# A change to a kernel

A Trainium2 kernel in raw Bass. Each change is traced through the code before it is run; then its result is given, and at the end why.

## The inputs

From the reference program:

~~~python
D_MODEL = 1024
BATCH = 1
SEQ = 512
DEPTH = 2
GRID_W = 64
CTX_LEN = 256
EPS = 1e-6
F_GROUPS = 4
F_GROUP_DIM = D_MODEL // 16
F_WIDTH = F_GROUPS * F_GROUP_DIM
M_HEADS = 4
M_HEAD_DIM = 3 * D_MODEL // 32
M_WIDTH = M_HEADS * M_HEAD_DIM
M_CHUNK = 64
K_CONV = 5
A_HEADS = 4
A_NOPE = 64
A_ROPE = 32
A_V = 3 * D_MODEL // 32
A_WIDTH = A_HEADS * A_V
Q_LORA = D_MODEL // 4
KV_LORA = D_MODEL // 8
Q_BLOCK = 128
ROPE_THETA = 10000.0
MLP_HIDDEN = 4 * D_MODEL
IN_WIDTHS = (F_WIDTH, M_WIDTH, M_WIDTH, M_WIDTH, M_WIDTH, 4 * M_HEADS, Q_LORA, KV_LORA, A_ROPE)
IN_WIDTH = F_WIDTH + 4 * M_WIDTH + 4 * M_HEADS + Q_LORA + KV_LORA + A_ROPE
MIX_WIDTH = F_WIDTH + M_WIDTH + A_WIDTH
HEAD_DIM = 64
A_Q_HEADS = 8
A_KV_HEADS = 2
B_GROUPS = ((128, 1), (512, 4), (2048, 16))
B_HEADS = 4
N_B = len(B_GROUPS)
D_FF = 4 * D_MODEL
A_Q_W = A_Q_HEADS * HEAD_DIM
A_KV_W = A_KV_HEADS * HEAD_DIM
B_W = B_HEADS * HEAD_DIM
IN_W = sum(IN_SIZES)
_drawn_inputs = setup_inputs
def setup_inputs(seed=0):
    out = dict(first_inputs(seed))
    for name, value in second_inputs(seed + 1).items():
        if name != "x":
            out[name + "_2"] = value
    return out
def setup_inputs(seed=0):
    import zlib
    import numpy as np
    out = dict(_drawn_inputs(seed))
    spreads = {}
    factors = {'g_norm1': 8.0,
     'g_norm2': 4.667,
     'g_mlstm': 8.0,
     'g_q_norm': 8.0,
     'g_kv_norm': 8.0,
     'g_final': 3.007,
     'g_mix_2': 4.308,
     'q_norm_a_2': 8.0,
     'k_norm_a_2': 8.0,
     'q_norm_b_2': 8.0,
     'k_norm_b_2': 8.0}
    for name, (base, spread) in spreads.items():
        noise = np.random.default_rng([zlib.crc32(name.encode()), seed]).standard_normal(out[name].shape)
        drawn = base * np.exp(spread * noise) if base else spread * noise
        out[name] = __import__('jax').numpy.asarray(drawn.astype(out[name].dtype))
    for name, factor in factors.items():
        out[name] = (out[name] * factor).astype(out[name].dtype)
    return out
~~~

## The kernel

This version passes the check below. Parts that the changes do not touch are left out, as marked.

~~~python
from contextlib import ExitStack, contextmanager
import concourse.bass as bass
from concourse import mybir
P = 128
D = 1024
KC = D // P
S = 512
C = 256
T_ALL = S + C
NT = S // P
NTC = T_ALL // P
EPS = 1e-6
MH, MD = 4, 96
NOPE, ROPE, AV = 64, 32, 96
# ... lines 15 to 18 left out
PAIR_COLS = 1024
QS, KS, VS = 96, 64, 96
HEADW = 2 * QS * 2 + KS + VS
PCOLS = 128
NEG = -1e30
# ... lines 24 to 30 stand in the diff
F32R = mybir.dt.float32r
ALU = mybir.AluOpType
ACT = mybir.ActivationFunctionType
AX = mybir.AxisListType
class Tally:
# ... lines 36 to 40 left out
        for i, per in self.frames:
# ... lines 42 to 44 left out
    def next(self, key, k=1):
        self.count[key] = self.count.get(key, 0) + k
        return self._value(key)
    def now(self, key, more=0):
        return self._value(key) + more
    @contextmanager
    def loop(self, n, name):
        where = (self.name, *self.path, name)
        per = self.per_pass.get(where, {})
        start = dict(self.count)
        tile = self.tile
        with self.e.Fori(0, n) as i:
            self.frames.append((i, per))
            self.path = (*self.path, name)
            yield i
            self.path = self.path[:-1]
            self.frames.pop()
        assert (self.tile - tile) % 2 == 0, where
        step = {k: v - start.get(k, 0) for k, v in self.count.items() if v != start.get(k, 0)}
        assert per in ({}, step), where
        self.per_pass[where] = step
        for k, v in step.items():
            self.count[k] += (n - 1) * v
def segments(n):
    return [(0, S)] if n == S else [(0, S), (S, n)]
def program(nc, io, per_pass):
    with ExitStack() as ctx:
        def sb(name, shape, dt=F32):
            return ctx.enter_context(nc.sbuf_tensor(name, shape, dt))
        def sem(name):
            return ctx.enter_context(nc.semaphore(name))
        x = sb("x", [P, KC, T_ALL])
        h_hi = sb("h_hi", [P, KC, T_ALL], F32R)
        h_lo = sb("h_lo", [P, KC, T_ALL], F32R)
        u_hi = sb("u_hi", [P, 4, T_ALL], F32R)
        u_lo = sb("u_lo", [P, 4, T_ALL], F32R)
        w_hi = [sb(f"w_hi{i}", [P, TILE], F32R) for i in range(2)]
        w_lo = [sb(f"w_lo{i}", [P, TILE], F32R) for i in range(2)]
        raw = [sb(f"raw{i}", [P, TILE]) for i in range(2)]
        arena = sb("arena", [P, ARENA])
        ident = sb("ident", [P, P])
# ... lines 86 to 91 stand in the diff
        eps = sb("eps", [P, 1])
        small = sb("small", [P, 80])
        pp = [ctx.enter_context(nc.psum_tensor(f"pair{i}", [P, PAIR_COLS], F32)) for i in range(4)]
        H32, U32 = h_hi[:].bitcast(F32), u_hi[:].bitcast(F32)
        def six(v):
            return v.rearrange("p a b -> p (a b)").rearrange("p (a b) -> p a b", b=S)
        u6_hi, u6_lo, U632 = six(u_hi[:]), six(u_lo[:]), six(U32)
        def area(off, *shape, parts=P):
            n = 1
            for s in shape:
                n *= s
            assert off + n <= ARENA, (off, shape)
            v = arena[0:parts, off:off + n]
            if len(shape) == 2:
                v = v.rearrange("p (a b) -> p a b", b=shape[1])
            if len(shape) == 3:
                v = v.rearrange("p (a b c) -> p a b c", b=shape[1], c=shape[2])
            return v
# ... lines 110 to 112 left out
        tile_used = sem("tile_used")
        job_act = sem("job_for_act")
        job_dve = sem("job_for_dve")
        pair_free = [sem(f"pair_free{i}") for i in range(4)]
        phase = sem("phase_done")
        phase_seen = sem("phase_seen")
# ... lines 119 to 121 left out
        const_in = {n: sem(f"const_in_{n}") for n in ("start", "fourier", "mla", "gqa", "dilated", "prm")}
        mod_in = [sem(f"mod_in{i}") for i in range(MOD_FIRST)]
        mod_used = sem("mod_used")
        act_dve = sem("act_dve")
        act_pool = sem("act_pool")
        act_pe = sem("act_pe")
        dve_act = sem("dve_act")
        dve_pe = sem("dve_pe")
# ... lines 130 to 149 left out
        x_in = sem("x_in")
        x_done = sem("x_chunk_final")
        h_ready = sem("h_chunk_ready")
        t_even = sem("x_scaled_even")
        mod_folded = sem("mod_folded")
        mod_first = [area(i * KC * 256, KC, 256) for i in range(MOD_FIRST)]
# ... lines 156 to 162 stand in the diff
        n_r = area(3 * T_ALL, T_ALL)
        n_t = [area((4 + i) * T_ALL, T_ALL) for i in range(2)]
        n_f = [area((6 + i) * T_ALL, T_ALL) for i in range(2)]
        m_r = [area((8 + i) * T_ALL, T_ALL) for i in range(2)]
# ... lines 167 to 187 left out
        W0 = D0 + 4 * T_ALL
        wgt = [[area(W0 + (d * 2 + i) * T_ALL, T_ALL) for i in range(2)] for d in range(2)]
        ce = [area(D0 + i * 772, 772, parts=MD) for i in range(2)]
        nms = [area(D0 + 2 * 772 + i * T_ALL, T_ALL, parts=36) for i in range(2)]
        HH0 = W0 + 8
        hh0 = area(HH0, NTC, MD)
        hh1 = area(HH0 + 576, NTC, MD)
# ... lines 195 to 200 stand in the diff
        a_acc = area(3840, T_ALL)
        a_r = area(4608, T_ALL)
        a_cos = area(5376, S, parts=96)
        a_sin = area(5888, S, parts=96)
        a_hw = area(6400, HEADW)
        a_qt = area(6944, T_ALL, parts=96)
        a_kt = area(7712, T_ALL, parts=96)
        a_t1 = area(8480, S, parts=96)
        a_t2 = area(8992, S, parts=96)
# ... lines 210 to 241 left out
        def head_units(n_q, q, k, v, scale, dv, chunks_ctx, p, pt, y):
            out = []
            for i in range(n_q):
                ctx_q = i >= NT
# ... lines 246 to 252 left out
        def pair_units(kind):
            out = []
            for u in range(2 * NT):
# ... lines 256 to 261 left out
                else:
# ... lines 263 to 266 left out
                    col = 128 * pr + 64 * hh
# ... lines 268 to 296 left out
        def decay_parts(j, d, ctx_q):
            cols, diag = spans(j, d, ctx_q)
            out = []
            for lo, hi in cols:
                if diag is None or not lo <= diag < hi:
                    out.append((negm_b[d], lo, hi))
                    continue
# ... lines 304 to 306 left out
                if diag + P < hi:
                    out.append((negm_b[d], diag + P, hi))
            return out
        S_PAIR = (1, 0, 1, 0, 1, 0)
# ... lines 311 to 324 stand in the diff
                    sp.wait_ge(w_lo_done, t.next(w_lo_done))
                    sp.dma_start(raw[slot][:], io["wt"][i * 2 + slot]).then_inc(raw_in[slot], 16)
            for slot in range(2):
                sp.wait_ge(raw_in[slot], 16 * (n_tiles // 2))
            sp.wait_ge(phase, N_PHASES * 4)
            sp.dma_start(io["out"], x[:, :, 0:S]).then_inc(out_done, 16)
            sp.wait_ge(out_done, 16)
        @block.tensor
        def _(pe):
            t = Tally(pe, "pe", per_pass)
            pe.sem_inc(tile_used, 2)
            pe.sem_inc(mod_used, MOD_FIRST)
            pe.sem_inc(pv_done, 2)
            def barrier():
                pe.drain().then_inc(phase, 1)
                pe.wait_ge(phase, t.next(phase, 4))
                pe.sem_inc(phase_seen, 1)
            def take_pair(p):
                pe.wait_ge(pair_free[p], t.next(pair_free[p]))
            def pair_read(p):
                pe.wait_ge(pair_free[p], t.now(pair_free[p], 1))
            def tile():
                slot = t.tile % 2
                t.tile += 1
                pe.wait_ge(w_lo_done, t.next("w_pe") + 2)
                return w_hi[slot], w_lo[slot]
            def passes(w, r):
                return ((w[0], r[0]), (w[0], r[1]), (w[1], r[0]))
            def feature_job(w, kc, rows, c0, m, width, rhs, n, p, signal, k_wait=None):
                take_pair(p)
                for k in range(kc):
                    if k_wait:
                        k_wait(k)
                    for i, (a, b) in enumerate(passes(w, rhs)):
                        for lo, hi in segments(n):
                            mm = pe.matmul(pp[p][0:m, lo:hi], a[0:rows, k * width + c0:k * width + c0 + m],
                                           b[0:rows, k, lo:hi], start=(k == 0 and i == 0),
                                           stop=(k == kc - 1 and i == 2))
                mm.then_inc(signal, 1)
            def plain_job(p, parts, signal):
                take_pair(p)
                for out, a, b, first, last in parts:
                    mm = pe.matmul(out, a, b, start=first, stop=last)
                mm.then_inc(signal, 1)
            U, H = (u_hi, u_lo), (h_hi, h_lo)
            def token_job(w, c0, m, width, toks, p, signal):
                take_pair(p)
                for at, tok in toks:
                    for k in range(KC):
                        for i, (a, b) in enumerate(passes(H, w)):
# ... lines 375 to 382 stand in the diff
                        out = pp[3][:, bass.ds(i * (4 * tiles) + (S + s * 4 + c * 2 + v), 3 - vectors)]
                        mm = pe.matmul(out, sums[:, v, c * P:(c + 1) * P], ones[:, 0:3 - vectors], start=True, stop=True)
# ... lines 385 to 403 stand in the diff
                plain_job(0, [(pp[0][:, a:b], ones[:], n_acc[:, a:b], True, True) for a, b in segments(n)], job_act)
            def h_wait(k):
                pe.wait_ge(h_ready, t.next(h_ready))
            def out_proj(kc, rows, n, tiles, per_tile, c_wide):
                j = 0
                for _ in range(tiles):
# ... lines 410 to 417 left out
            def mlp_group(n, layer, i, first_group):
# ... lines 419 to 428 left out
                if layer < 3:
                    for s in range(MOD_RING):
                        pe.wait_ge(mod_folded, t.next(mod_folded) + MOD_RING)
# ... lines 432 to 437 left out
            def fourier(n):
# ... lines 439 to 444 left out
                pe.wait_ge(const_in["fourier"], t.next("fourier", 16))
# ... lines 446 to 452 left out
                for c in range(2):
                    cols = [slice(c * 256 + a * P, c * 256 + (a + 1) * P) for a in range(2)]
                    parts = [(pp[c][:, 0:S], f_v[:, i, cols[a]], f_c[:, a, i, :], i + a == 0, i == NT - 1 and a == 1)
# ... lines 456 to 461 left out
            def mlstm(n):
                ctx_q = n > S
# ... lines 464 to 472 left out
                pe.wait_ge(dve_pe, t.next(dve_pe))
                for p, src in ((0, gi), (1, ga)):
                    take_pair(p)
                    for i in range(NTC):
                        mm = pe.transpose(pp[p][:, i * 36:(i + 1) * 36], src[:, i * P:(i + 1) * P], ident[0:36, 0:36])
                    mm.then_inc(job_dve if p == 0 else job_act, 1)
# ... lines 479 to 483 left out
                def turn_output():
                    pe.wait_ge(dve_pe, t.next(dve_pe))
                    take_pair(1)
                    for i in range(n // P):
                        mm = pe.transpose(pp[1][0:MD, i * P:(i + 1) * P], hh0[:, i, :], ident[:])
                    mm.then_inc(job_dve, 1)
                project()
                for h in range(MH):
                    for d in range(2):
                        pe.wait_ge(dve_pe, t.next(dve_pe))
                        plain_job(1 - d, [(pp[1 - d][:, a:b], ones[0:36, :], nms[d][:, a:b], True, True)
                                          for a, b in segments(T_ALL)], job_act)
                    if h + 1 < MH:
                        project()
                    if h:
# ... lines 499 to 504 stand in the diff
                        key = slice(258 + j * P, 258 + (j + 1) * P) if j < NT else slice((j - NT) * P, (j - NT + 1) * P)
                        parts = [(pp[p][:, 0:S], co[1][:, key], co[0][:, 258:258 + S], True, True)]
                        if j >= NT and ctx_q:
                            parts.append((pp[p][:, S:T_ALL], co[1][:, key], co[0][:, 0:C], True, True))
                        plain_job(p, parts, job_dve)
                    scores(0)
                    for j in range(NTC):
# ... lines 512 to 515 left out
                        for d in range(2):
                            pe.wait_ge(weighted, t.next(weighted))
                            for lo, hi in spans(j, d, ctx_q)[0]:
                                for at in range(lo, hi, P):
                                    i = at // P
                                    col = i * 97 if i < NT else S + (i - NT) * 97
                                    first = j == i == 0 or j == i == NT
                                    mm = pe.matmul(pp[2 + d][:, col:col + 97], wgt[d][j % 2][:, at:at + P],
                                                   va[:, j, h, :], start=first, stop=j == NTC - 1,
                                                   skip_group_check=True)
                            if d == 1:
                                mm.then_inc(pv_done, 1)
                turn_output()
                pe.wait_ge(dve_pe, t.next(dve_pe))
                out_proj(MH, MD, n, 2, 4, 512)
            def attend(units):
                m = len(units)
                for k in steps(units):
                    if k < m:
# ... lines 535 to 537 left out
                        for a, b, lo, hi in u["s"]:
                            mm = pe.matmul(pp[p][:, lo:hi], a, b, start=True, stop=True)
                        mm.then_inc(job_dve, 1)
                    if 0 <= k - 2 < m:
                        pe.wait_ge(probs_sb, t.next(probs_sb))
                    if 0 <= k - 1 < m:
                        u = units[k - 1]
                        pair_read((k - 1) % 2)
                        for c, _ in u["v"]:
                            mm = pe.transpose(pp[2][:, c:c + P], u["p"][:, c:c + P], ident[:])
                        mm.then_inc(probs_t, 1)
                    if 0 <= k - 3 < m:
                        u = units[k - 3]
                        pe.wait_ge(y_done, t.next(y_done))
                        if u["yt"]:
                            width, col = u["yt"]
                            if col == 0:
                                pe.wait_ge(yt_free, t.next(yt_free))
                            mm = pe.transpose(pp[3][0:width, S + col:S + col + P], u["y"][:, 0:width], ident[:])
                            if u["end"]:
                                mm.then_inc(job_act, 1)
                    if 0 <= k - 2 < m:
                        u = units[k - 2]
                        for i, (c, v) in enumerate(u["v"]):
                            mm = pe.matmul(pp[3][:, 0:u["dv"]], u["pt"][:, c:c + P], v,
# ... lines 563 to 644 left out
            def gates():
# ... lines 646 to 651 left out
                for _ in range(4):
                    w = tile()
                    for c in range(2):
                        take_pair(c)
                        for out, ks in ((0, range(4)), (S, range(4, 6))):
                            for k in ks:
                                for i, (a, b) in enumerate(passes(w, (u6_hi, u6_lo))):
                                    mm = pe.matmul(pp[c][:, out:out + S], a[:, k * 256 + c * P:k * 256 + (c + 1) * P],
# ... lines 660 to 687 left out
        def _(act):
            t = Tally(act, "act", per_pass)
            for p in range(4):
                act.sem_inc(pair_free[p], 1)
            def barrier():
                act.drain().then_inc(phase, 1)
                act.wait_ge(phase, t.next(phase, 4))
                act.sem_inc(phase_seen, 1)
            def finish(ins, *signals):
                ins.then_inc(own_act, 1)
                act.wait_ge(own_act, t.next(own_act))
                for s in signals:
                    act.sem_inc(s, 1)
            def split():
                slot = t.tile % 2
                t.tile += 1
                act.wait_ge(raw_in[slot], t.next(raw_in[slot], 16))
                act.wait_ge(tile_used, t.next("split"))
                act.activation(w_hi[slot][:], raw[slot][:], ACT.Copy).then_inc(w_hi_done, 1)
            def job(last=False):
                if last:
                    act.wait_ge(tile_used, t.now("split", 1))
                else:
                    act.wait_ge(job_act, t.next(job_act))
            def rsqrt_mean(out, psum, width, p, to=act_dve):
                finish(act.activation(out, psum, ACT.Ln, bias=eps[0:out.shape[0], 0:1], scale=1.0 / width),
                       *([pair_free[p]] if p is not None else []))
                act.activation(out, out, ACT.Exp, scale=-0.5).then_inc(to, 1)
            def load_mod(layer, slots, i, s):
                act.dma_start(slots[s].rearrange("p a b -> p (a b)"),
                              io["modw"][i * len(slots) + (layer * MODT + s)]).then_inc(mod_in[s], 16)
            def first_mod():
# ... lines 720 to 731 stand in the diff
                act.activation(n_sq[j % 2][:, 0:n], x[:, j, 0:n], ACT.Square).then_inc(act_dve, 1)
            def norm(n, which=None, fresh=False, early=None):
                if fresh:
                    for j in range(KC):
# ... lines 736 to 739 left out
                job()
                if which is None:
# ... lines 742 to 745 left out
                for j in range(KC):
# ... lines 747 to 750 left out
                    for s, (a, b) in enumerate(segments(n)):
                        ins = act.activation(h_hi[:, j, a:b], n_t[j % 2][:, a:b], ACT.Identity,
                                             bias=mod[:, 24 * which + j, s:s + 1], scale=gain[:, which, j, s:s + 1])
                    ins.then_inc(act_dve, 1)
# ... lines 755 to 796 left out
            def mlstm(n):
                ctx_q = n > S
# ... lines 799 to 810 left out
                for v in range(2):
                    split()
                    for i in range(3):
# ... lines 814 to 816 left out
                        act.activation(va[:, 2 * i:2 * i + 2, 2 * v:2 * v + 2, 0:MD], src, ACT.Copy)\
                           .then_inc(pair_free[p], 1)
                job()
                act.activation(emc.rearrange("p a b -> p (a b)"), pp[1][:, 0:NTC * 36], ACT.Exp).then_inc(pair_free[1], 1)
# ... lines 821 to 832 left out
                def output(h):
                    act.wait_ge(dve_act, t.next(dve_act))
                    act.activation(u_hi[0:MD, h, 0:n], yf[:, 0:n], ACT.Copy).then_inc(act_dve, 1)
                project()
                for h in range(MH):
# ... lines 838 to 846 left out
                    if h + 1 < MH:
                        project()
                    act.wait_ge(dve_act, t.next(dve_act))
                    if h:
                        output(h - 1)
# ... lines 852 to 857 stand in the diff
                            act.wait_ge(pool_act, t.next(pool_act))
                        else:
                            act.wait_ge(decay_free, free)
                        for d in range(2):
                            row = 32 * d + h
                            for src, lo, hi in decay_parts(j, d, ctx_q):
                                ins = act.activation(dec[d][j % 2][:, lo:hi], src[:, lo:hi], ACT.Exp,
                                                     bias=ac[:, j, row:row + 1])
                            ins.then_inc(act_dve, 1)
# ... lines 867 to 870 left out
            def attend(units, dest):
                m = len(units)
                for k in steps(units):
                    if 0 <= k - 4 < m and units[k - 4]["end"]:
                        job()
                        psum, hi, _, _ = dest(k - 4)
                        act.activation(hi, psum, ACT.Copy).then_inc(act_dve, 1)
                    if k < m:
# ... lines 879 to 881 left out
                        act.activation(u["p"][:, u["lo"]:u["hi"]], src[:, u["lo"]:u["hi"]], ACT.Exp,
                                       bias=nbc[:, k % 8:k % 8 + 1], scale=u["scale"],
                                       accum_out=rsc[:, k % 8:k % 8 + 1]).then_inc(pair_free[k % 2], 1)
# ... lines 885 to 889 left out
            def mla(n, layer):
                barrier()
                act.dma_start(arena[0:96, 5376:6400], io["mrope"]).then_inc(const_in["mla"], 16)
                act.dma_start(a_hw, io["headw"][layer * MH]).then_inc(head_w, 16)
# ... lines 894 to 936 left out
            def gqa():
                act.dma_start(arena[:, 0:B0], io["brope"][0]).then_inc(const_in["gqa"], 16)
                rope_chunks(1, 1, PKA, False)
                for i in range(2):
                    job(last=i == 1)
                    act.activation(g_va[:, 2 * i:2 * i + 2, :].rearrange("p a b -> p (a b)"), pp[i][:, 0:256], ACT.Copy)\
                       .then_inc(pair_free[i], 1)
# ... lines 944 to 946 left out
            def dilated():
                barrier()
                act.dma_start(arena[:, 0:B0], io["brope"][1]).then_inc(const_in["dilated"], 16)
                act.dma_start(d_mask.rearrange("p a b -> p (a b)"), io["mask"]).then_inc(const_in["dilated"], 16)
                for g in range(3):
                    split()
                    for i in range(2):
                        job(last=i == 1)
                        act.activation(d_v[:, g, 2 * i:2 * i + 2, :].rearrange("p a b -> p (a b)"), pp[i][:, 0:S],
                                       ACT.Copy).then_inc(pair_free[i], 1)
# ... lines 957 to 959 left out
            def gates():
# ... lines 961 to 968 left out
                for i in range(4):
                    split()
                    for c in range(2):
                        act.wait_ge(dve_act, t.next(dve_act))
                        act.activation(h_hi[:, 2 * i + c, 0:S], mx_f[2 * c], ACT.Copy).then_inc(act_dve, 1)
                barrier()
                for i in range(4):
                    split()
                    square(2 * i, S)
                    square(2 * i + 1, S)
# ... lines 979 to 985 stand in the diff
            for layer in range(2):
                n = T_ALL if layer == 0 else S
                norm(T_ALL, 0, fresh=layer == 0, early=fourier_constants)
                fourier(n)
# ... lines 990 to 1003 left out
        def _(dve):
            t = Tally(dve, "dve", per_pass)
            dve.sem_inc(w_lo_done, 2)
            dve.sem_inc(sq_free, 2)
            dve.sem_inc(decay_free, 2)
            dve.sem_inc(num_free, 1)
            dve.sem_inc(yt_free, 1)
            dve.sem_inc(rope_done, 2)
            dve.sem_inc(mod_folded, MOD_RING)
            def barrier():
                dve.drain().then_inc(phase, 1)
                dve.wait_ge(phase, t.next(phase, 4))
                dve.sem_inc(phase_seen, 1)
            def finish(ins, *signals):
                ins.then_inc(own_dve, 1)
                dve.wait_ge(own_dve, t.next(own_dve))
                for s in signals:
                    dve.sem_inc(s, 1)
            def split():
                slot = t.tile % 2
                t.tile += 1
                t.next("split")
                dve.wait_ge(w_hi_done, t.next(w_hi_done))
                dve.tensor_tensor(w_lo[slot][:], raw[slot][:], w_hi[slot][:].bitcast(F32), ALU.subtract)\
                   .then_inc(w_lo_done, 1)
            def job(last=False):
                if last:
                    dve.wait_ge(tile_used, t.now("split", 1))
                else:
                    dve.wait_ge(job_dve, t.next(job_dve))
            def heard(k=1):
                dve.wait_ge(act_dve, t.next(act_dve, k))
            def residual(j, n, p, which, squares=False):
                for s, (a, b) in enumerate(segments(n)):
                    ins = dve.scalar_tensor_tensor(x[:, j, a:b], pp[p][:, a:b], mod[:, 16 + 24 * which + j, s:s + 1],
                                                   x[:, j, a:b], ALU.mult, ALU.add)
                if not squares:
                    ins.then_inc(pair_free[p], 1)
# ... lines 1042 to 1047 left out
            def add_square(j, n):
                heard()
                if j == 0:
                    ins = dve.tensor_copy(n_acc[:, 0:n], n_sq[0][:, 0:n])
                else:
                    ins = dve.tensor_tensor(n_acc[:, 0:n], n_acc[:, 0:n], n_sq[j % 2][:, 0:n], ALU.add)
# ... lines 1054 to 1062 left out
            def fold(layer, s, w, sums, vectors, signal):
                dve.wait_ge(mod_in[s], t.next(mod_in[s], 16))
                dve.sem_inc(phase_seen, 1)
                for k in range(KC):
                    for v in range(vectors):
                        out, c = sums[:, v, :], cact[:, layer, k, v:v + 1]
                        if k == 0:
                            ins = dve.tensor_scalar(out, w[:, k, :], c, None, ALU.mult)
                        else:
                            ins = dve.scalar_tensor_tensor(out, w[:, k, :], c, out, ALU.mult, ALU.add)
                    finish(ins, *([signal] if k == KC - 1 else []))
            def first_mod():
                heard()
# ... lines 1076 to 1095 stand in the diff
                        if which == 0 and t.count.get("first", 0) == 0:
                            dve.sem_inc(x_done, 1)
                        add_square(j, n)
                    t.count["first"] = 1
                barrier()
                heard()
                if which is None:
                    for j in range(KC):
                        finish(dve.scalar_tensor_tensor(x[:, j, 0:n], x[:, j, 0:n], gfin[:, j:j + 1], n_r[:, 0:n],
                                                        ALU.mult, ALU.mult), x_done)
# ... lines 1106 to 1109 left out
                for j in range(KC):
# ... lines 1111 to 1114 left out
                    for s, (a, b) in enumerate(segments(n)):
                        ins = dve.tensor_scalar(n_f[j % 2][:, a:b], n_t[j % 2][:, a:b], gain[:, which, j, s:s + 1],
# ... lines 1117 to 1121 left out
            def mlp(n, layer):
                def ring_fold(s):
                    if layer < 3:
                        dve.wait_ge(mod_used, t.next(mod_used) + MOD_FIRST - MOD_RING)
                        fold(layer + 1, s, mod_ring[s], fold_ring[s], 2 if layer == 0 else 1, mod_folded)
                def group(last):
                    for half in range(2):
                        split()
                        for c in range(2):
# ... lines 1131 to 1134 left out
                            dve.tensor_tensor(u_lo[:, 2 * half + c, 0:n], m_f[c][:, 0:n], U32[:, 2 * half + c, 0:n],
                                              ALU.subtract).then_inc(hid_lo, 1)
                    for half in range(2):
                        split()
                        for c in range(4):
                            job(last=c == 3)
                            residual(4 * half + c, n, c % 2, 1, last and layer < 3)
                group(False)
                with t.loop(HID // GRP - 2, f"mlp{layer}"):
# ... lines 1144 to 1150 stand in the diff
                    job()
                    dve.tensor_copy(f_v[:, i, :], pp[i % 2][:, 0:512]).then_inc(pair_free[i % 2], 1)
                for c in range(2):
                    heard()
                    dve.tensor_tensor(u_lo[:, c, 0:n], pp[c][:, 0:n], U32[:, c, 0:n], ALU.subtract)\
                       .then_inc(pair_free[c], 1)
                out_proj(n, 1, 8)
            def mlstm(n):
                ctx_q = n > S
# ... lines 1160 to 1165 left out
                F, B_ = slice(0, 32), slice(32, 36)
                for src, dst in ((gx, gf), (gi, gp)):
# ... lines 1168 to 1170 left out
                    ins = dve.tensor_copy(dst[B_, C:T_ALL], src[B_, 0:S][:, ::-1])
# ... lines 1172 to 1178 left out
                for src, dst in ((gp, gi), (gb, ga), (gf, g_negm)):
# ... lines 1180 to 1182 left out
                    ins = dve.tensor_copy(dst[B_, 0:S], src[B_, C:T_ALL][:, ::-1])
                ins.then_inc(dve_pe, 1)
                split()
                job()
                dve.tensor_copy(ac.rearrange("p a b -> p (a b)"), pp[0][:, 0:NTC * 36]).then_inc(pair_free[0], 1)
# ... lines 1188 to 1192 left out
                def normalise(h):
                    groups = [(0, NT, 0)] + ([(NT, NTC, S)] if ctx_q else [])
                    for d in range(2):
# ... lines 1196 to 1199 left out
                        for lo, hi, at in groups:
                            ins = dve.tensor_copy(c_den[:, lo:hi], num(lo, hi, at)[:, :, 96])
# ... lines 1202 to 1206 left out
                        for lo, hi, at in groups:
                            ins = dve.tensor_tensor(out[:, lo:hi, :], num(lo, hi, at)[:, :, 0:96],
# ... lines 1209 to 1215 left out
                    dve.tensor_tensor(hh0[:, 0:nt, :], hh0[:, 0:nt, :],
                                      c_rr[:, 0:nt].unsqueeze(2).to_broadcast([P, nt, MD]), ALU.mult).then_inc(dve_pe, 1)
# ... lines 1218 to 1225 left out
                for h in range(MH):
                    for d in range(2):
                        row = 32 * d + h
                        dve.tensor_scalar(nms[d], g_negm, ident[0:36, row:row + 1], None, ALU.mult).then_inc(dve_pe, 1)
                    if h:
                        normalise(h - 1)
                    for a in range(2):
                        out = co[a][:, 0:770]
                        for k in range(5):
                            w = prm[0:MD, PCONV + (a * MH + h) * 5 + k:PCONV + (a * MH + h) * 5 + k + 1]
                            if k == 0:
                                ins = dve.tensor_scalar(out, pad[a][:, 0:770], w, None, ALU.mult)
                            else:
                                ins = dve.scalar_tensor_tensor(out, pad[a][:, k:k + 770], w, out, ALU.mult, ALU.add)
                            finish(ins, *([dve_act] if k == 4 else []))
                    for a in range(2):
                        dve.wait_ge(pool_dve, t.next(pool_dve))
                        finish(dve.reciprocal(ce[a][:, 0:770], ce[a][:, 0:770]))
                        finish(dve.scalar_tensor_tensor(co[a][:, 0:770], co[a][:, 0:770], MD ** -0.5 if a == 0 else 1.0,
                                                        ce[a][:, 0:770], ALU.mult, ALU.mult),
                               dve_pe, *([dve_act, dve_pool] if a else []))
                    if h + 1 < MH:
                        project()
                    if h:
                        output(h - 1)
# ... lines 1251 to 1256 stand in the diff
                        for d in range(2):
                            cols, _ = spans(j, d, ctx_q)
                            heard()
                            for lo, hi in cols:
                                ins = dve.tensor_tensor(wgt[d][j % 2][:, lo:hi], pp[S_PAIR[j]][:, lo:hi],
                                                        dec[d][j % 2][:, lo:hi], ALU.mult)
                            if d == 0:
                                ins.then_inc(weighted, 1)
                            else:
                                finish(ins, weighted, pair_free[S_PAIR[j]], decay_free)
# ... lines 1267 to 1270 left out
            def attend(units, dest):
                m = len(units)
                for k in steps(units):
                    if 0 <= k - 4 < m and units[k - 4]["end"]:
                        heard()
                        psum, _, hi32, lo = dest(k - 4)
                        dve.tensor_tensor(lo, psum, hi32, ALU.subtract).then_inc(yt_free, 1)
# ... lines 1278 to 1289 left out
                    if 0 <= k - 2 < m:
# ... lines 1291 to 1294 left out
                        dve.tensor_scalar(u["y"][:, u["y_col"]:u["y_col"] + u["dv"]], pp[3][:, 0:u["dv"]],
                                          rrc[:, c:c + 1], None, ALU.mult).then_inc(y_done, 1)
# ... lines 1297 to 1327 left out
            def rope_chunks(count, per_tile, dests):
                split()
                for i in range(count):
# ... lines 1331 to 1337 left out
                    dve.tensor_tensor(dests[i], r_tm[i % 2], r_r[i % 2], ALU.mult).then_inc(rope_done, 1)
# ... lines 1339 to 1351 left out
            def gates():
# ... lines 1353 to 1361 left out
                for i in range(4):
                    split()
                    for c in range(2):
# ... lines 1365 to 1367 left out
                        dve.tensor_tensor(a, pp[c][:, 0:S], gate[0][:, j, :], ALU.mult)
                        finish(dve.tensor_tensor(b, pp[c][:, S:2 * S], gate[1][:, j, :], ALU.mult), pair_free[c])
                        finish(dve.tensor_tensor(a, a, b, ALU.add), dve_act)
                        heard()
                        dve.tensor_tensor(h_lo[:, j, 0:S], a, H32[:, j, 0:S], ALU.subtract)
                barrier()
                for i in range(4):
                    split()
                    for c in range(2):
# ... lines 1377 to 1385 stand in the diff
                norm(T_ALL, 0, fresh=layer == 0)
                fourier(n)
                mlstm(n)
                mla(n)
# ... lines 1390 to 1401 left out
        def _(pool):
            t = Tally(pool, "pool", per_pass)
            pool.sem_inc(hid_full, 2)
            pool.sem_inc(hid_lo, 2)
            def barrier():
                pool.drain().then_inc(phase, 1)
                pool.wait_ge(phase, t.next(phase, 4))
                pool.sem_inc(phase_seen, 1)
            def norm(n):
                barrier()
                pool.wait_ge(act_pool, t.next(act_pool))
                for j in range(0, KC, 2):
                    if j:
                        pool.wait_ge(h_ready, t.next(h_ready, 2) - 1)
                    pool.tensor_tensor(n_t[0][:, 0:n], x[:, j, 0:n], n_r[:, 0:n], ALU.mult).then_inc(t_even, 1)
# ... lines 1417 to 1431 left out
            def mlstm(n):
                ctx_q = n > S
# ... lines 1434 to 1436 left out
                for a in range(2):
                    pool.memset(pad[a][:, 0:2], 0.0)
                    pool.memset(pad[a][:, 258:260], 0.0)
                    ins = pool.memset(pad[a][:, 772:774], 0.0)
                ins.then_inc(pool_dve, 1)
                for h in range(MH):
# ... lines 1443 to 1447 left out
                    for j in range(NTC):
# ... lines 1449 to 1451 left out
                        for d in range(2):
                            diag = spans(j, d, ctx_q)[1]
                            sign = 1 if d == 0 else -1
                            ins = pool.affine_select(out=dec[d][j % 2][:, diag:diag + P], in_=negm_b[d][:, diag:diag + P],
# ... lines 1456 to 1474 left out
            for layer in range(2, 4):
# ... lines 1476 to 1479 left out
                pool.wait_ge(const_in["dilated"], t.next("dilated", 32))
# ... lines 1481 to 1487 left out
def _w_tile(w, cols=None, rows=P):
    import numpy as np
    k = w.shape[0] // rows
    t = np.zeros((P, TILE), w.dtype)
    t[:rows, :k * w.shape[1]] = w.reshape(k, rows, -1).transpose(1, 0, 2).reshape(rows, -1)
    return t
# ... lines 1494 to 1501 left out
def _weights(a):
    import numpy as np
    tiles = []
    fw, mw = 256, MH * MD
    for l in range(2):
# ... lines 1507 to 1516 left out
        tiles.append(_w_tile(g))
        for v in range(2):
            tiles.append(_w_tile(w[:, v0 + 192 * v:v0 + 192 * (v + 1)]))
        qk = [_w_tile(np.concatenate([w[:, b + MD * h:b + MD * (h + 1)] for b in (q0, k0)], 1)) for h in range(MH)]
        tiles.append(qk[0])
# ... lines 1522 to 1527 stand in the diff
        tiles.append(_w_tile(w[:, cq0:cq0 + 256]))
        tiles.append(_w_tile(w[:, ckv0:ckv0 + 128]))
        kr = np.zeros((D, 192), w.dtype)
        kr[:, 64:96] = w[:, kr0:kr0 + 32]
        kr[:, 160:192] = w[:, kr0:kr0 + 32][:, _swap32()]
        tiles.append(_w_tile(kr))
        oa = o[fw + mw:]
        for c in range(2):
            tiles.append(_w_tile(oa[:, c * 512:(c + 1) * 512], rows=AV))
# ... lines 1537 to 1567 left out
def _constants():
# ... lines 1569 to 1580 left out
    parts = []
# ... lines 1582 to 1587 left out
    row, col = np.arange(S) // 64, np.arange(S) % 64
# ... lines 1589 to 1629 left out
    prm = np.zeros((4, P, PCOLS), f4)
    cv = np.zeros((4, P, KC, 2), f4)
    modw = np.zeros((4 * MODT, P, KC * 256), f4)
# ... lines 1633 to 1665 left out
    out.update(prm=prm, cv=np.ascontiguousarray(cv.transpose(1, 0, 2, 3).reshape(P, -1)), modw=modw, headw=headw)
    return out
_OUT = (P, KC, S)
def build(nc, arrays, per_pass):
    io = {k: nc.dram_tensor(f"in_{k}_dram", v.shape, F32, kind="ExternalInput").ap() for k, v in arrays.items()}
# ... lines 1671 to 1684 left out
~~~

## The check

Each version is built for the chip and then run in the instruction-level simulator with its race detector on. The run must end, and the outputs must be finite and agree with the reference within bounds. A version can fail by a data race, a semaphore race, a deadlock, NaN or inf, wrong values, a read of memory that it has not written, or a refusal by the build. The simulator fills memory that was never written with NaN and refuses most reads of bytes that still belong to an earlier tile. The race detector takes semaphore waits and drains, with what follows from them, as order. Queue order serves between TensorE's matmuls and transposes, except in the row-tile case below; on another engine it does not order a compute instruction's write after an earlier compute instruction's read, whatever the distance. It also counts as data races, when nothing orders them, two engines on one PSUM bank and 32-partition quadrant, reads included; two matmuls from different row tiles of one tiling mode into one bank and quadrant; and two Pool instructions in which different Q7 cores both read or both write the same 16 partitions, the cores being counted from each operand's start partition. A wait on an engine's compute instruction covers its earlier compute instructions. Most reads of SBUF or PSUM bytes last written under another tensor's name are refused, padding included.

## Change 1, to the kernel above

~~~diff
--- before.py
+++ after.py
@@ -24,7 +24,7 @@
 PB, PG1, PG2, PGQ, PGKV, PBI, PBF, PCONV, PGM = 0, 48, 56, 64, 66, 67, 68, 69, 109
 PQA, PKA, PQB = 64, 65, 66
 MODT = 24
-MOD_FIRST, MOD_RING = 6, 3
+MOD_FIRST, MOD_RING, MOD_UP = 6, 3, 12
 ARENA = 15360
 N_PHASES = 1 + 2 * 5 + 1 + 2 * 6 + 1
 F32 = mybir.dt.float32
@@ -86,6 +86,8 @@
         ones = sb("ones", [P, P])
         prm = sb("prm", [P, PCOLS])
         cact = sb("cact", [P, 4, KC, 2])
+        c_hi = sb("c_hi", [P, KC, 2], F32R)
+        c_lo = sb("c_lo", [P, KC, 2], F32R)
         mod = sb("mod", [P, 48, 2])
         gain = sb("gain", [P, 2, KC, 2])
         gfin = sb("gfin", [P, KC])
@@ -156,7 +158,7 @@
         mod_ring = [area(12 * T_ALL + i * KC * 256, KC, 256) for i in range(MOD_RING)]
         cvec = area(MOD_FIRST * KC * 256, 4, KC, 2)
         cexp = area(MOD_FIRST * KC * 256 + 4 * KC * 2, 4, KC, 2)
-        fold_first = [area(MOD_FIRST * KC * 256 + 8 * KC * 2 + i * S, 2, 256) for i in range(MOD_FIRST // 2)]
+        rows_first = [area(MOD_FIRST * KC * 256 + 8 * KC * 2 + i * 1024, 1024, parts=2) for i in range(2)]
         fold_ring = [area(4 * T_ALL + i * S, 2, 256) for i in range(MOD_RING)]
         n_sq = [area(i * T_ALL, T_ALL) for i in range(2)]
         n_acc = area(2 * T_ALL, T_ALL)
@@ -195,6 +197,8 @@
         hsq = area(HH0 + 1152, NTC, MD)
         yf = area(HH0 + 1728, T_ALL, parts=MD)
         og = area(OG0, T_ALL, parts=MD)
+        rows_late = area(W0 + 4 * T_ALL, 256)
+        late_cols = (pp[1][:, 0:4], pp[1][:, S:S + 4], pp[0][:, 0:4])
         a_cq = area(0, 2, T_ALL)
         a_ckv = area(1536, T_ALL)
         a_sq = area(2304, 2, T_ALL)
@@ -311,14 +315,12 @@
         @block.sync
         def _(sp):
             t = Tally(sp, "sp", per_pass)
-            sp.dma_start(x[:].rearrange("p a b -> p (a b)"), io["xt"]).then_inc(x_in, 16)
-            with t.loop(MODT // MOD_FIRST, "mod") as i:
-                for s in range(MOD_FIRST):
-                    used = t.next(mod_used)
-                    if s % 2 == 0:
-                        sp.wait_ge(mod_used, used)
-                        sp.dma_start(mod_first[s].rearrange("p a b -> p (a b)"), io["modw"][i * MOD_FIRST + s])\
-                          .then_inc(mod_in[s], 16)
+            for ti in range(0, MOD_UP, 2):
+                sp.wait_ge(mod_used, ti + 1)
+                sp.dma_start(mod_first[ti % MOD_FIRST].rearrange("p a b -> p (a b)"), io["modw"][ti])\
+                  .then_inc(mod_in[ti % MOD_FIRST], 16)
+                if ti == 4:
+                    sp.dma_start(x[:].rearrange("p a b -> p (a b)"), io["xt"]).then_inc(x_in, 16)
             n_tiles = io["wt"].shape[0]
             with t.loop(n_tiles // 2, "tiles") as i:
                 for slot in range(2):
@@ -375,8 +377,6 @@
                             mm = pe.matmul(pp[p][:, at:at + m], a[:, k, tok], b[:, k * width + c0:k * width + c0 + m],
                                            start=(k == 0 and i == 0), stop=(k == KC - 1 and i == 2))
                 mm.then_inc(signal, 1)
-            def mod_column(tiles, i, at):
-                return pp[3][:, bass.ds(i * (4 * tiles) + (S + at), 2)]
             def folded_products(tiles, i, s, sums, vectors):
                 for c in range(2):
                     for v in range(vectors):
@@ -385,19 +385,43 @@
                 mm.then_inc(mod_used, 1)
             def first_mod():
                 pe.wait_ge(dve_pe, t.next(dve_pe))
-                pe.sem_inc(phase_seen, 1)
-                with t.loop(MODT // MOD_FIRST, "mod") as i:
-                    for s in range(MOD_FIRST):
-                        if s % 2:
-                            pe.wait_ge(dve_pe, t.next(dve_pe))
-                            folded_products(MOD_FIRST, i, s, fold_first[s // 2], 2)
-                            continue
-                        pe.wait_ge(mod_in[s], t.next(mod_in[s], 16))
-                        for c in range(2):
-                            for k in range(KC):
-                                mm = pe.matmul(mod_column(MOD_FIRST, i, s * 4 + c * 2), mod_first[s][:, k, c * P:(c + 1) * P],
-                                               cact[:, 0, k, :], start=(k == 0), stop=(k == KC - 1))
-                        mm.then_inc(mod_used, 1)
+                def turn(g):
+                    pe.wait_ge(dve_pe, t.next(dve_pe))
+                    for c in range(8):
+                        mm = pe.transpose(pp[3][:, S + 16 * g + 2 * c:S + 16 * g + 2 * c + 2],
+                                          rows_first[g % 2][:, c * P:(c + 1) * P], ident[0:2, 0:2])
+                    mm.then_inc(job_dve, 1)
+                for ti in range(MOD_UP):
+                    g, at = ti // 4, ti % 4 * 256
+                    if ti % 4 == 0:
+                        take_pair(g)
+                    pe.wait_ge(mod_in[ti % MOD_FIRST], t.next(mod_in[ti % MOD_FIRST], 16))
+                    for k in range(KC):
+                        mm = pe.matmul(pp[g][0:2, at:at + 256], cact[:, 0, k, :], mod_first[ti % MOD_FIRST][:, k, :],
+                                       start=(k == 0), stop=(k == KC - 1))
+                    mm.then_inc(mod_used, 1)
+                    if ti == 7:
+                        turn(0)
+                turn(1)
+                turn(2)
+            def late_mod():
+                for m in range(3):
+                    w = tile()
+                    take_pair(m % 2)
+                    for k in range(KC):
+                        for i, (a, b) in enumerate(((c_hi, w[0]), (c_lo, w[0]), (c_hi, w[1]))):
+                            mm = pe.matmul(pp[m % 2][0:2, 0:256], a[:, k, :], b[:, k * 256:(k + 1) * 256],
+                                           start=(k == 0 and i == 0), stop=(k == KC - 1 and i == 2))
+                    mm.then_inc(tile_used, 1)
+                take_pair(1)
+                take_pair(0)
+                for m in range(3):
+                    pe.wait_ge(act_pe, t.next(act_pe))
+                    for c in range(2):
+                        mm = pe.transpose(late_cols[m][:, 2 * c:2 * c + 2],
+                                          rows_late[32 * m:32 * m + 2, c * P:(c + 1) * P],
+                                          ident[32 * m:32 * m + 2, 32 * m:32 * m + 2])
+                mm.then_inc(job_dve, 1)
             def norm(n):
                 barrier()
                 pe.wait_ge(dve_pe, t.next(dve_pe))
@@ -499,6 +523,8 @@
                         turn_output()
                     w = tile()
                     feature_job(w, KC, P, 0, MD, 96, H, n, 0, tile_used)
+                    if ctx_q:
+                        late_mod()
                     pe.wait_ge(dve_pe, t.next(dve_pe, 2))
                     def scores(j):
                         p = S_PAIR[j]
@@ -720,12 +746,10 @@
                 act.dma_start(prm[:], io["prm"][0]).then_inc(const_in["prm"], 16)
                 act.wait_ge(const_in["start"], 48)
                 act.activation(cexp, cvec, ACT.Exp, scale=-1.0).then_inc(act_dve, 1)
-                with t.loop(MODT // MOD_FIRST, "mod") as i:
-                    for s in range(MOD_FIRST):
-                        used = t.next(mod_used)
-                        if s % 2:
-                            act.wait_ge(mod_used, used)
-                            load_mod(0, mod_first, i, s)
+                for ti in range(1, MOD_UP, 2):
+                    act.wait_ge(mod_used, ti + 1)
+                    load_mod(0, mod_first, ti // MOD_FIRST, ti % MOD_FIRST)
+                act.wait_ge(x_in, 16)
             def square(j, n):
                 act.wait_ge(x_done, t.next(x_done))
                 act.wait_ge(sq_free, t.next(sq_free))
@@ -852,6 +876,12 @@
                     split()
                     job(last=True)
                     finish(act.activation(og[:, 0:n], pp[0][0:MD, 0:n], ACT.Exp, scale=-1.0), pair_free[0], act_pool)
+                    if ctx_q:
+                        for m in range(3):
+                            split()
+                            job(last=True)
+                            finish(act.activation(rows_late[32 * m:32 * m + 2, :], pp[m % 2][0:2, 0:256], ACT.Copy),
+                                   pair_free[m % 2], act_pe)
                     for j in range(NTC):
                         free = t.next(decay_free)
                         if j < NT or ctx_q:
@@ -979,7 +1009,6 @@
             act.dma_start(ident[:], io["ident"]).then_inc(const_in["start"], 16)
             act.dma_start(gfin[:], io["gfin"]).then_inc(const_in["start"], 16)
             act.dma_start(cvec.rearrange("p a b c -> p (a b c)"), io["cv"]).then_inc(const_in["start"], 16)
-            act.wait_ge(x_in, 16)
             barrier()
             first_mod()
             split()
@@ -1076,20 +1105,40 @@
                 finish(dve.tensor_scalar(cexp, cexp, 1.0, None, ALU.add))
                 finish(dve.reciprocal(cexp, cexp))
                 finish(dve.tensor_tensor(cact[:], cvec, cexp, ALU.mult), dve_pe)
-                with t.loop(MODT // MOD_FIRST, "mod"):
-                    for s in range(1, MOD_FIRST, 2):
-                        fold(0, s, mod_first[s], fold_first[s // 2], 2, dve_pe)
-                for s in range(0, MOD_FIRST, 2):
-                    t.next(mod_in[s], 16 * (MODT // MOD_FIRST))
-                set_mod(MODT)
-            def set_mod(tiles):
+                finish(dve.tensor_copy(c_hi[:], cact[:, 0]))
+                dve.tensor_tensor(c_lo[:], cact[:, 0], c_hi[:].bitcast(F32), ALU.subtract)
+                for g in range(MOD_UP // 4):
+                    dve.wait_ge(mod_used, t.next(mod_used, 4) + MOD_FIRST)
+                    finish(dve.tensor_copy(rows_first[g % 2], pp[g][0:2, :]), pair_free[g], dve_pe)
                 dve.wait_ge(const_in["prm"], t.next("prm", 16))
-                dve.wait_ge(mod_used, t.next(mod_used, tiles) + MOD_FIRST)
+                for g in range(MOD_UP // 4):
+                    job()
+                finish(dve.tensor_tensor(mod[:, 0:24, :], pp[3][:, S:S + 48].rearrange("p (a b) -> p a b", b=2),
+                                         prm[:, PB:PB + 24].unsqueeze(2).to_broadcast([P, 24, 2]), ALU.add))
+                set_gain(0, PG1)
+                for s in range(MOD_FIRST):
+                    t.next(mod_in[s], 16 * (MOD_UP // MOD_FIRST))
+            def late_mod(h):
+                for m in range(3):
+                    split()
+                job()
+                for m in range(3):
+                    c = 24 + 6 * h + 2 * m
+                    ins = dve.tensor_tensor(mod[:, c:c + 2, :], late_cols[m].rearrange("p (a b) -> p a b", b=2),
+                                            prm[:, PB + c:PB + c + 2].unsqueeze(2).to_broadcast([P, 2, 2]), ALU.add)
+                finish(ins, pair_free[0], pair_free[1])
+                if h == MH - 1:
+                    set_gain(1, PG2)
+            def set_gain(which, col):
+                dve.scalar_tensor_tensor(gain[:, which], mod[:, 24 * which + 8:24 * which + 16, :], 1.0,
+                                         prm[:, col:col + 8].unsqueeze(2).to_broadcast([P, 8, 2]), ALU.add, ALU.mult)
+            def set_mod():
+                dve.wait_ge(const_in["prm"], t.next("prm", 16))
+                dve.wait_ge(mod_used, t.next(mod_used, 0) + MOD_FIRST)
                 finish(dve.tensor_tensor(mod[:], pp[3][:, S:S + 96].rearrange("p (a b) -> p a b", b=2),
                                          prm[:, PB:PB + 48].unsqueeze(2).to_broadcast([P, 48, 2]), ALU.add))
-                for which, col in ((0, PG1), (1, PG2)):
-                    dve.scalar_tensor_tensor(gain[:, which], mod[:, 24 * which + 8:24 * which + 16, :], 1.0,
-                                             prm[:, col:col + 8].unsqueeze(2).to_broadcast([P, 8, 2]), ALU.add, ALU.mult)
+                set_gain(0, PG1)
+                set_gain(1, PG2)
             def norm(n, which=None, fresh=False):
                 if fresh:
                     for j in range(KC):
@@ -1144,7 +1193,7 @@
                     group(False)
                 group(True)
                 if layer < 3:
-                    set_mod(0)
+                    set_mod()
             def fourier(n):
                 split()
                 for i in range(n // P):
@@ -1251,6 +1300,8 @@
                     split()
                     dve.wait_ge(pool_dve, t.next(pool_dve))
                     dve.reciprocal(og[:, 0:n], og[:, 0:n])
+                    if ctx_q:
+                        late_mod(h)
                     for j in range(NTC):
                         job()
                         dve.wait_ge(pv_done, t.next(pv_done))
@@ -1377,9 +1428,9 @@
                         job(last=c == 1)
                         residual(2 * i + c, S, c, 0, squares=True)
             dve.wait_ge(const_in["start"], 48)
-            dve.wait_ge(x_in, 16)
             barrier()
             first_mod()
+            dve.wait_ge(x_in, 16)
             split()
             for layer in range(2):
                 n = T_ALL if layer == 0 else S
@@ -1522,6 +1573,9 @@
         for h in range(MH):
             tiles += qk[h + 1:h + 2]
             tiles.append(_w_tile(w[:, o0 + MD * h:o0 + MD * (h + 1)]))
+            if l == 0:
+                tiles += [_w_tile(a["w_mod"][l][:, 256 * (MOD_UP + 3 * h + m):256 * (MOD_UP + 3 * h + m + 1)])
+                          for m in range(3)]
         om = o[fw:fw + mw]
         for c in range(2):
             tiles.append(_w_tile(om[:, c * 512:(c + 1) * 512], rows=MD))
~~~

### Trace

1. The hunks in order.
- Constants add `MOD_UP` = 12.
- SBUF gains `c_hi`, `c_lo` (64 B per partition each).
- The arena gets `rows_first` (replacing `fold_first`), `rows_late` and `late_cols` (pp[1], pp[0]).
- Sync unrolls six even mod loads and issues `x` after ti 4.
- PE loses `mod_column`, rewrites `first_mod` and adds `late_mod`, called in mlstm when `ctx_q`.
- Act unrolls the odd loads, moves its `x_in` wait, and copies late rows.
- DVE rewrites `first_mod`, splits `set_mod`, adds `late_mod`, and moves its `x_in` wait.
- `_weights` adds three tiles per head for l = 0.

2. Load ring. PE opens `mod_used` at 6. Sync waits for 1, 3, 5, 7, 9, 11; act for 2, 4, 6, 8, 10, 12. Tile 6 goes into slot 0 at value 7, which tile 0's last matmul gives; tile 11 goes into slot 5 at 12, which tile 5 gives. PE waits for 16 on each `mod_in` for tiles 0 to 5 and 32 for tiles 6 to 11. Each semaphore's second DMA is issued only after its first was consumed, so no wait can be met by a mixture. Act's index is (ti // 6) * 6 + ti % 6 = ti. Act stalls here, but PE and DVE need nothing more from it in `first_mod`: no cycle.

3. First products. Each output is `pp[g][0:2, at:at + 256]`, with a [P,2] fp32 stationary and 256 moving columns. Offsets 0 and 256 share a bank, 512 and 768 the next. Each group ends before the next start clears the bank's bits, and data survive a clear. DVE waits for 10, 14 and 18: exactly tiles 3, 7 and 11. Its copy reads pair g while PE writes pair g+1, so the banks differ.

4. Does the g = 2 copy overwrite `rows_first[0]` under turn(0)? Turn(0) is issued after tile 7 and before tile 8. Value 18 comes from tile 11's matmul, and the TensorE page states that matmuls complete in program order, so the transposes have finished. `dve_pe` runs 1 (`cact`), 2, 3, 4; PE takes 1, then 2, 3, 4 in its turns. Three `job_dve` increments meet three `job()` calls.

5. Layout. Row v, column 128c of group g lands at S + 16g + 2c + v, so chunk 8g + c fills `mod[:, 0:24, :]`. All 48 columns are written before the read. `rows_first` spans 12416 to 14464, above `cexp`'s end at 12416 and below 15360. `finish` orders `mod` before `set_gain(0, PG1)`.

6. What went with the removed waits? `x` is read by act and DVE after their new `x_in` waits; pool reads it only after the norm barrier, which both engines join after those waits. Act's squares overwrite the mod slots, but `square` waits for `x_done`, which DVE raises only after three jobs, that is, after all PE reads.

7. Later counts. PE's `mod_used` ends at 18. `ring_fold` first waits for 13 + 6 - 3 = 16, and its fourth for 19, given by the first ring product. After 24 ring tiles `set_mod` wants 36 + 6 = 42, and PE has 6 + 12 + 24 = 42. DVE advances `mod_in` by 32 for each slot, two loads each. Act's ring loads lie in left-out lines. `mod_folded`, opened with `MOD_RING`, would suit them, but that cannot be shown.

8. Tile order. The weight list for head h is `qk[h+1]`, the o tile, then three mod tiles; PE calls `project()`, the o job, then `late_mod`. Twelve new tiles keep parity even. Act and DVE split one tile ahead (the `split()` after `first_mod`), so `split(); job(last=True)` waits for the tile just consumed. DVE splits three times without a job; each needs only `w_hi_done`, and act's split needs a tile already used, so nothing closes a cycle. Tile 12 + 3h + m gives chunk 24 + 6h + 2m, matching `c`.

9. Pairs in `late_mod`. Pair 0: taken for m = 0 after act frees `og`'s input, freed by act, taken for m = 2, freed by act, taken for the columns, freed by DVE. Pair 1: taken for m = 1 (for h > 0 the turned output must first be released), freed by act, taken again, freed by DVE. Takes and frees balance. `scores(0)` wants pair 1 and so follows DVE's read. `job_dve` order on PE is turned output, late, scores; DVE consumes in the same order.

10. Row tiles. Transposes with K = 2 start at partitions 0, 32 and 64, so they are different row tiles. Would two share a bank? `late_cols` places them in pp[1] first bank, pp[1] second bank and pp[0] first bank: no sharing. The 128-row products there were read by act and released through `take_pair` first. Input and identity start on the same partition, and the identity slice is diagonal, so it is a true 2 x 2 identity.

11. Act's copy goes from PSUM partition 0 to SBUF partition 32m with two partitions, a quadrant start each time. The Trainium skill does not say that ScalarE must keep input and output on one quadrant; its VectorE hold model treats different start quadrants as runnable. The output is SBUF fp32, so the PSUM write rule does not apply.

12. Does `rows_late` overlap a live buffer? It covers W0 + 3072 to W0 + 3328. `wgt` ends at W0 + 3072, and `yf` ends at W0 + 2504. `OG0` and `D0` are left out, so separation from `og` is not shown; `area` checks only the upper end. Reuse by the next head is ordered: act's copy waits for a tile issued on PE after the previous transposes.

13. Operands. `c_hi` is rounded into F32R by DVE and `c_lo` is the remainder, after `finish`; PE reads them many barriers later. Three products keep near-fp32 accuracy. `set_gain(1, PG2)` at h = 3 reads chunks 32 to 39, all written and waited for, and the MLP norm follows a barrier. Chunks 16 to 23, used by the mixer residuals, are not rewritten.

14. Space. If `TILE` is 2048 (left out), the shown tensors sum: x, h and u 98304, w and raw 49152, arena 61440, ident, ones and prm 1536, cact 256, mod 384, gain 128, gfin 32, eps 4, small 320, total 211556. Adding 128 gives 211684, below about 208 KiB even with small padding.

15. Weighing. No printed line yields a fault. The riskiest new access is the group of transposes from three row tiles, closed by the three banks in `late_cols`. What stays open is `rows_late` against the unseen `OG0` and the unseen act ring waits. The forecast is a pass.

Verdict before the run: it passes the check (chance of passing: 80 in 100).

### Result

The version passed the check. It also gave the right result on a Trainium2 chip.

## Why change 1 passed

A near version failed with a data race:

~~~text
PsumBankConflict: PSUM bank conflict (core 0): PE WRITE(pair1) and the earlier PE WRITE(pair1) both use PSUM bank 2, partitions 0-31, and nothing orders them: the earlier instruction is PE instruction #1064 and engine PE is only synchronized with PE instructions through #1038. PSUM collision: two Tensor Engine matmuls from different row tiles (stationary operands at SBUF partitions 0 and 32, tiling mode 32x128) write the same PSUM bank quadrant (partitions 0-127 and 0-127) without ordering. The PE array runs different row tiles of one tiling mode concurrently; on trn2 this is NRT error 1004 (PSUM_COLLISION) at 4 or more fp32 columns per matmul and silently wrong sums at 1-2 columns.
[cut]
~~~

From that version to this one:

~~~diff
--- before.py
+++ after.py
@@ -199,4 +199,5 @@
         og = area(OG0, T_ALL, parts=MD)
         rows_late = area(W0 + 4 * T_ALL, 256)
+        late_cols = (pp[1][:, 0:4], pp[1][:, S:S + 4], pp[0][:, 0:4])
         a_cq = area(0, 2, T_ALL)
         a_ckv = area(1536, T_ALL)
@@ -414,8 +415,9 @@
                     mm.then_inc(tile_used, 1)
                 take_pair(1)
+                take_pair(0)
                 for m in range(3):
                     pe.wait_ge(act_pe, t.next(act_pe))
                     for c in range(2):
-                        mm = pe.transpose(pp[1][:, 4 * m + 2 * c:4 * m + 2 * c + 2],
+                        mm = pe.transpose(late_cols[m][:, 2 * c:2 * c + 2],
                                           rows_late[32 * m:32 * m + 2, c * P:(c + 1) * P],
                                           ident[32 * m:32 * m + 2, 32 * m:32 * m + 2])
@@ -1121,8 +1123,9 @@
                     split()
                 job()
-                finish(dve.tensor_tensor(mod[:, 24 + 6 * h:30 + 6 * h, :],
-                                         pp[1][:, 0:12].rearrange("p (a b) -> p a b", b=2),
-                                         prm[:, PB + 24 + 6 * h:PB + 30 + 6 * h].unsqueeze(2).to_broadcast([P, 6, 2]),
-                                         ALU.add), pair_free[1])
+                for m in range(3):
+                    c = 24 + 6 * h + 2 * m
+                    ins = dve.tensor_tensor(mod[:, c:c + 2, :], late_cols[m].rearrange("p (a b) -> p a b", b=2),
+                                            prm[:, PB + c:PB + c + 2].unsqueeze(2).to_broadcast([P, 2, 2]), ALU.add)
+                finish(ins, pair_free[0], pair_free[1])
                 if h == MH - 1:
                     set_gain(1, PG2)
~~~

The easiest place to break was the last loop of PE's `late_mod`. Its transposes read `rows_late[32 * m:32 * m + 2, ...]`, so their stationary operands start at SBUF partitions 0, 32 and 64: three row tiles. The TensorE and PSUM skill pages say that such tiles run concurrently, and that two of them must not write one PSUM bank and quadrant at once.

The near version wrote `pp[1][:, 4 * m + 2 * c:4 * m + 2 * c + 2]`, twelve columns of one bank. Its message names pair1, bank 2, and stationary partitions 0 and 32, which match m = 0 and m = 1. `pe.wait_ge(act_pe, ...)` orders each transpose after act's copy, not after the preceding transpose.

`late_cols` gives each m its own bank: `pp[1][:, 0:4]`, `pp[1][:, S:S + 4]`, `pp[0][:, 0:4]`. The pair of transposes for one m shares a bank, but also a row tile, where queue order serves. `take_pair(0)` holds the transposes back until act has copied the m = 2 product out of the third bank, and DVE releases both pairs after its three reads. The rule comes from the skill pages and the message. The passing version also gave the right result on a chip.

The trace in hindsight. The forecast was right. Step 10 decided it: three starting partitions set against the three banks of `late_cols`.

Step 2 is false where it says "PE and DVE need nothing more from it in `first_mod`". Act loads the six odd tiles, and PE waits for them on `mod_in`. There is still no cycle, because act's wait for tile ti needs only that tile ti - 6 was consumed. Step 1 also lists `late_cols` under the arena, but it is three views of PSUM pairs.

Step 7 left act's ring waits open, step 12 `OG0` and `D0`, and step 14 assumed `TILE` = 2048; all rest on left-out lines. The check settles that the build fits and that no race was reported over `rows_late`. The chip run also settles that act's copy to partitions 32 and 64, for which step 11 found no rule in the skill, gives right values.

To carry over. When small transposes or matmuls of one tiling mode read operands at different 32-partition starts, list the PSUM bank and quadrant that each one writes: those of different row tiles must not share a bank and quadrant without a real ordering, since TensorE queue order does not serve between them.
